# A change to a kernel

A Trainium2 kernel in raw Bass. Each change is traced through the code before it is run; then its result is given, and at the end why.

## The inputs

From the reference program:

~~~python
D_MODEL = 1024
BATCH = 1
SEQ = 512
DEPTH = 1
EPS = 1e-6
HG_HEADS = 8
HG_DK = 128
HG_DV = D_MODEL // HG_HEADS
HG_KW = HG_HEADS * HG_DK
HG_VW = HG_HEADS * HG_DV
HG_CHUNK = 32
CONV_WIDTH = D_MODEL
CONV_K = 31
IN_SIZES = (HG_KW, HG_KW, HG_VW, HG_VW, CONV_WIDTH, CONV_WIDTH, D_MODEL, D_MODEL)
IN_SPLITS = tuple(int(s) for s in np.cumsum(IN_SIZES)[:-1])
N_IN = sum(IN_SIZES)
PEER_HEADS = 8
PEER_NKEYS = 128
PEER_EXPERTS = PEER_NKEYS * PEER_NKEYS
PEER_DQ = 256
PEER_TOPK = 16
PEER_BLOCK = 128
DEPTH_2 = 2
N_MIXERS = 3
HEAD_DIM = 64
BLOCK = 128
D_FF = 4 * D_MODEL
A_HEADS = D_MODEL // HEAD_DIM
A_GROUPS = ((128, 1, 6), (512, 4, 5), (2048, 16, 5))
B_HEADS = D_MODEL // (2 * HEAD_DIM)
C_HEADS = D_MODEL // HEAD_DIM
C_KV_HEADS = 4
C_GROUP = C_HEADS // C_KV_HEADS
GRID_W = 64
ROPE_THETA = 10000.0
AXIS_ROPE_DIM = HEAD_DIM // 2
NUM_BUCKETS = 32
REL_MAX_DISTANCE = 1024
REL_BIAS_HEADS = A_HEADS
_drawn_inputs = setup_inputs
def setup_inputs(seed=0):
    out = dict(first_inputs(seed))
    for name, value in second_inputs(seed + 1).items():
        if name != "x":
            out[name + "_2"] = value
    return out
def setup_inputs(seed=0):
    import zlib
    import numpy as np
    out = dict(_drawn_inputs(seed))
    spreads = {}
    factors = {'ada_b': 2.876,
     'norm1_g': 6.731,
     'hg_norm_g': 8.0,
     'conv_b': 7.927,
     'conv_ln_g': 8.0,
     'conv_ln_b': 8.0,
     'norm2_g': 6.133,
     'norm_mix_g_2': 4.848,
     'norm_final_g_2': 8.237,
     'b_lambda_2': 4.903,
     'b_subln_g_2': 46.441,
     'norm_mlp_g_2': 3.424}
    for name, (base, spread) in spreads.items():
        noise = np.random.default_rng([zlib.crc32(name.encode()), seed]).standard_normal(out[name].shape)
        drawn = base * np.exp(spread * noise) if base else spread * noise
        out[name] = jnp.asarray(drawn.astype(out[name].dtype))
    for name, factor in factors.items():
        out[name] = (out[name] * factor).astype(out[name].dtype)
    return out
~~~

## The kernel

This version passes the check below. Parts that the changes do not touch are left out, as marked.

~~~python
import itertools
from contextlib import ExitStack, contextmanager
import numpy as np
import concourse.bass as bass
from concourse import mybir
from concourse.alu_op_type import AluOpType as ALU
P = 128
T = 512
D = 1024
KT = D // P
TT = T // P
EPS = 1e-6
HEADS = 8
CONV_K = 31
LEVELS = (64, 32, 16, 8, 4, 2, 1)
PEER_HEADS, NKEYS, TOPK = 8, 128, 16
SLOTS = PEER_HEADS * TOPK
# ... lines 18 to 23 stand in the diff
ORDER = (3, 0, 1, 2)
FIRST, HOT, BETWEEN = 24, 24, 12
U_BUFS, V_BUFS = 5, 4
LAMBDA_INIT = 0.8 - 0.6 * float(np.exp(-0.3))
NEG = -1.0e30
LOWEST = -3.0e38
STRIP = T + (TT - 1) * P
RING = 4
BANKS = 4
Q_ADA1, Q_HEADS, Q_GATES, Q_WA, Q_WB, Q_WOUT, Q_WQ, Q_PEER = 0, 2, 6, 10, 11, 12, 13, 15
Q_QKV_A, Q_WO_A, Q_MLP_A = 47, 50, 51
Q_QKV_B, Q_WO_B, Q_MLP_B, Q_END = 59, 62, 63, 71
# ... lines 36 to 45 left out
RS_HEAD, RS_LN, RS_B = 1, 9, 15
SPLIT_NORM = {0: 0, 1: 1, 3: 2, 4: 3, 5: 4, 6: 5}
# ... lines 48 to 53 stand in the diff
    def value(self):
        v = self.count
# ... lines 56 to 58 left out
    def mark(self, ins):
        ins.then_inc(self.sem, 1)
        self.count += 1
    def wait(self):
        self.eng.wait_ge(self.sem, self.value())
    def done(self, ins):
        self.mark(ins)
        self.wait()
# ... lines 67 to 72 left out
    def loop(self, n, per):
        at = self.count
        with self.eng.Fori(0, n) as i:
            self.regs.append((i, per))
            yield i
            self.regs.pop()
        assert self.count - at == per, (self.count - at, per)
        self.count = at + n * per
def build(nc, panels, xT, cols, consts, lmask, keysT, oh, rel, blam, ada_rest, u_rows, v_rows, outT, gdram, adram, btab, strips_dram):
# ... lines 82 to 84 left out
    AX = mybir.AxisListType
    v_, s_, g_, t_ = nc.vector, nc.scalar, nc.gpsimd, nc.tensor
    ctx = ExitStack()
    with ctx:
        def sb(name, shape, dt=F32):
# ... lines 90 to 95 left out
        def sem(name):
            return ctx.enter_context(nc.semaphore(name))
        ps = ctx.enter_context(nc.psum_tensor("ps", [P, 8, 512], F32))
# ... lines 99 to 103 left out
        uT, uT_r = both("uT", [P, KT, T])
        ring, ring_r = both("ring", [P, RING, KT, P])
        high_w = sb("high_w", [P, RING, KT, P], F32R)
        sq, sq_r = both("sq", [P, KT, T])
        st = sb("st", [P, 4, T])
        ms, sr, rt, rstd = (st[:, n, :] for n in range(4))
# ... lines 110 to 112 left out
        between_r = sb("between", [P, 19968 - 4 * KT * T], F32R)
        part_x = sb("part_x", [P, KT, T], F32R)
        sb("rest", [P, 27520 - 19968 - KT * T])
# ... lines 116 to 120 left out
        ident, iota = cst[:, 0:P], cst[:, P:2 * P]
        def view(at, *shape):
            n = int(np.prod(shape))
            a = arena[:, at:at + n]
            if len(shape) == 1:
                return a
            names = "abcd"[:len(shape)]
            return a.rearrange("p (" + " ".join(names) + ") -> p " + " ".join(names),
                               **{names[k]: shape[k] for k in range(1, len(shape))})
        og, cv, sga, sgb = (view(4096 * n, KT, T) for n in range(4))
        og_r, cv_r, sga_r = parts[:3]
        at = 4096
# ... lines 133 to 196 left out
        qT, kT = (view(4096 * n, KT, T) for n in range(2))
        qT_r, kT_r = parts[:2]
        vtok = view(8192, TT, D)
        pb = view(12288, 2, 2, TT, T)
# ... lines 201 to 210 stand in the diff
        nm = sb("nm", [P, 4, TT])
        rz = sb("rz", [P, 2, TT])
        zt = sb("zt", [P, 4, TT])
# ... lines 214 to 219 left out
        w_slot = [sem(f"w_slot{i}") for i in range(RING)]
        hi_ready, lo_ready = sem("hi_ready"), sem("lo_ready")
        gemm_done = sem("gemm_done")
        bank_free = [sem(f"bank_free{i}") for i in range(BANKS)]
# ... lines 224 to 233 left out
        strips_out = sem("strips_out")
# ... lines 235 to 239 left out
        lvl_done, lvl_evac, v_free = sem("lvl_done"), sem("lvl_evac"), sem("v_free")
        o_copied, osq_ready, og_ready = sem("o_copied"), sem("osq_ready"), sem("og_ready")
# ... lines 242 to 248 left out
        hot_ready, gmm_done, g_evac = (sem(n) for n in ("hot_ready", "gmm_done", "g_evac"))
# ... lines 250 to 257 left out
        vt_done, vt_sb = sem("vt_done"), sem("vt_sb")
# ... lines 259 to 271 stand in the diff
        out_done, carried = sem("out_done"), sem("carried")
# ... lines 273 to 316 left out
        def _(pe):
# ... lines 318 to 594 left out
            def attention(s, r, q_qkv, q_wo):
# ... lines 596 to 600 left out
                def token_major(j):
                    pe.wait_ge(bank_free[j % BANKS], 2 * (q_qkv + 2) + j // BANKS + 1)
                    if 8 * s + j >= 2:
                        pe.wait_ge(vt_sb, 8 * s + j - 1)
                    for tt in range(TT):
                        last = t_.transpose(ps[:, 4 + j % 2, tt * P:(tt + 1) * P], vf[:, j % 2, tt * P:(tt + 1) * P], ident)
                    last.then_inc(vt_done, 1)
                for j in range(8):
                    panel(q_qkv + 2, j, (uT_r, sq_r))
                    if j:
                        token_major(j - 1)
                token_major(7)
# ... lines 613 to 627 stand in the diff
                    for hh in range(2):
                        own = slice(64 * hh, 64 * hh + 64)
                        t_.matmul(ps[:, (2 * qt + hh) % BANKS, :], qT[own, n, qt * P:(qt + 1) * P], kT[own, n, :],
                                  start=True, stop=True).then_inc(a["lg_done"], 1)
                def turn(par, src, u, qt):
                    pe.wait_ge(a["pn_ready"], u * 4 + (qt + 1))
                    pe.wait_ge(a["pt_ready"], u * 4 + (qt + 1))
                    for kt in range(TT):
                        last = t_.transpose(ps[:, 4 + qt % 2, kt * P:(kt + 1) * P],
                                            pb[:, par, src, qt, kt * P:(kt + 1) * P], ident)
                    last.then_inc(a["tr_done"], 1)
                def weighted(n, par, hh, u, kt):
# ... lines 640 to 659 stand in the diff
                    if u:
                        pe.wait_ge(b_out, u)
                    for qt in range(TT):
                        last = t_.matmul(ps[:, 7, qt:qt + 1], sq[:, 0, qt * P:(qt + 1) * P], ones[:, 0:1], start=True, stop=True)
                    last.then_inc(stat_done, 1)
                def spread_b(u):
                    pe.wait_ge(rs_sqrt, u + RS_B + 1)
                    for qt in range(TT):
                        last = t_.matmul(ps[:, 7, qt * P:(qt + 1) * P], norm_b[:, 2, qt:qt + 1].to_broadcast([P, P]), ident,
                                         start=True, stop=True)
                    last.then_inc(b_spread, 1)
                def round_b(n):
                    for p in range(TT):
# ... lines 673 to 679 left out
                        for qt in ((), (0,), (1, 2), (3,))[p]:
                            turn(n % 2, 0, n, qt)
                        if p == 2 and n >= 2:
                            spread_b(n - 2)
                    if n == B_HEADS - 1:
# ... lines 685 to 702 stand in the diff
                                             start=True, stop=True)
                    last.then_inc(alb_done, 1)
# ... lines 705 to 727 left out
        def _(act):
# ... lines 729 to 835 left out
            def head(h, hh, q8, ahead, before=True, last=False):
# ... lines 837 to 862 left out
                for n in range(7):
# ... lines 864 to 873 left out
                    s_.activation(db[:, n % 2, :], db[:, n % 2, :], ACT.Exp).then_inc(e_ready, 1)
# ... lines 875 to 880 left out
                if not (isinstance(h, int) and h == HEADS - 1):
# ... lines 882 to 890 stand in the diff
            value_copy(Q_HEADS, 2)
            head(0, 0, Q_HEADS, 2, before=False)
            make_strips(0)
            with act.Fori(0, HEADS // 2 - 2) as i:
# ... lines 895 to 1094 left out
                down(e + 1)
                last_before(5 if s == 1 else 7, e + 2)
# ... lines 1097 to 1104 stand in the diff
                    s_.activation(vtok[:, :, j * P:(j + 1) * P], ps[:, 4 + j % 2, :].rearrange("p (a b) -> p a b", a=TT),
                                  ACT.Copy).then_inc(vt_sb, 1)
                for j in range(24):
# ... lines 1108 to 1110 left out
                        root(RS_NORM[2 if s == 0 else 5], 3 if s == 0 else 6)
                    if j == 1 and s == 0:
# ... lines 1113 to 1119 stand in the diff
                        token_major(j - 17)
                token_major(7)
                def exp(n, par, hh, qt, e=None):
                    act.wait_ge(a["nm_ready"], n * 8 + ((4 * hh + qt if e is None else e) + 1))
                    s_.activation(pb[:, par, hh, qt, :], pb[:, par, hh, qt, :], ACT.Exp, bias=nm[:, 2 * par + hh, qt:qt + 1], scale=-1.0,
                                  accum_out=zt[:, 2 * par + hh, qt:qt + 1]).then_inc(a["p_ready"], 1)
                def turned(to, u, qt):
# ... lines 1127 to 1142 stand in the diff
                    act.wait_ge(a["o_ready"], u + 2)
                    act.wait_ge(stat_done, u + RS_B)
                    s_.activation(sq[:, 0, :], sq[:, 1 + u % 2, :], ACT.Square).then_inc(bsq_ready, 1)
                def high_b(u):
                    act.wait_ge(b_out, u + 1)
                    s_.activation(kT_r[:, u, :], act_out[:, 0, :], ACT.Copy).then_inc(b_high, 1)
                def round_b(n):
                    more = n + 1 < B_HEADS
                    for e in range(2 * TT):
                        if more:
                            exp(n + 1, (n + 1) % 2, e % 2, e // 2, e)
                            if e >= 6 and n + 3 < B_HEADS:
                                strips(2 * n + 6 + e % 2, e % 2)
                        if e == TT - 1 and n:
                            copied_b(n - 1)
                        if e >= TT - 1 and e < 2 * TT - 1:
# ... lines 1159 to 1194 stand in the diff
                else:
                    strips(2, 0)
                    strips(3, 1)
# ... lines 1198 to 1216 left out
        def _(ve):
# ... lines 1218 to 1222 left out
            def carry_waits():
                ve.sem_inc(carried, 1)
# ... lines 1225 to 1672 left out
            S.wait()
            down(0, q + GROUPS - 1, 3)
            norms_2_3()
            def attention(s, q_qkv):
                a = att[s]
                if s:
                    rsqrt(RS_NORM[5], D)
# ... lines 1680 to 1693 stand in the diff
                            S.mark(v_.scalar_tensor_tensor(out=hT[:, k, :], in0=hT[:, k, :], scalar=col("final", k), in1=sr[:],
# ... lines 1695 to 1728 stand in the diff
                    S.done(v_.reciprocal(rz[:, 1, :], z[1]))
                    S.mark(v_.scalar_tensor_tensor(out=zeps[:, n, :], in0=z[0], scalar=EPS, in1=z[0], op0=ALU.mult, op1=ALU.mult))
                    S.done(v_.scalar_tensor_tensor(out=rz[:, 0, :], in0=z[0], scalar=lamc[:, 3:4], in1=rz[:, 1, :],
                                                   op0=ALU.mult, op1=ALU.mult))
                def combine_b(n, qt):
                    v_.scalar_tensor_tensor(out=pb[:, n % 2, 0, qt, :], in0=pb[:, n % 2, 1, qt, :], scalar=rz[:, 0, qt:qt + 1],
                                            in1=pb[:, n % 2, 0, qt, :], op0=ALU.mult, op1=ALU.add).then_inc(a["pn_ready"], 1)
# ... lines 1736 to 1758 left out
                def round_b(n):
                    for e in range(2 * TT):
                        if n + 1 < B_HEADS:
                            if e < 2:
                                strip_wait(n + 1, e)
# ... lines 1764 to 1770 left out
                            root_b(n - 2)
# ... lines 1772 to 1790 stand in the diff
                    S.done(v_.tensor_tensor(gm[:, 1, :], wg[:, 0, :], wg[:, 1, :], ALU.add))
                    S.done(v_.tensor_tensor(gm[:, 1, :], gm[:, 1, :], wg[:, 2, :], ALU.add))
                    S.done(v_.reciprocal(gm[:, 2, :], gm[:, 1, :]))
# ... lines 1794 to 1808 stand in the diff
                    ve.wait_ge(o_high, KT)
                    v_.tensor_tensor(qT_r[:, 7, :], qT[:, 7, :], kT_r[:, 7, :], ALU.subtract).then_inc(a["oT_ready"], 1)
                else:
                    for e in range(2 * TT):
                        if e < 2:
                            strip_wait(0, e)
# ... lines 1815 to 1831 left out
            norm(7, lambda k: col("final2", k))
# ... lines 1833 to 1839 stand in the diff
            for s in (f_ready, lvl_evac, o_copied, att[1]["o_ready"]):
                po.sem_inc(s, 1)
            def low(i, j):
                po.wait_ge(hi_ready, i * RING + (j + 1))
                g_.tensor_tensor(ring_r[:, j], ring[:, j], high_w[:, j], ALU.subtract).then_inc(lo_ready, 1)
            def second_attention():
# ... lines 1846 to 1892 stand in the diff
            at_b = 8 * (Q_WO_B - Q_HEADS) // RING
            at_gates = 8 * (Q_GATES - Q_HEADS) // RING
            with po.Fori(0, at_gates) as i:
# ... lines 1896 to 1899 left out
            for k in range(KT):
                for j in range(RING):
                    if j == 2:
                        po.wait_ge(og_high, k + 1)
                        g_.tensor_tensor(og_r[:, k, :], og[:, k, :], sq_r[:, k, :], ALU.subtract).then_inc(og_low, 1)
# ... lines 1905 to 1929 left out
            for n in range(16 * GROUPS):
                low(at_peer + n // RING, n % RING)
                if n == 14:
                    po.wait_ge(expert_ready, 1)
# ... lines 1934 to 1938 left out
                        gather_v(k)
# ... lines 1940 to 1956 stand in the diff
            low(at_b, RING - 1)
            with po.Fori(0, N_SPLIT // RING - at_b - 1) as i:
                for j in range(RING):
# ... lines 1960 to 1997 left out
    s_, t_ = np.arange(P)[:, None], np.arange(P)[None, :]
# ... lines 1999 to 2009 left out
    h0 = 0
    for g, (win, dil, nh) in enumerate(A_GROUPS):
# ... lines 2012 to 2028 left out
        args.append(nc.dram_tensor(name, a.shape, mybir.dt.from_np(a.dtype), kind="ExternalInput").ap())
# ... lines 2030 to 2032 left out
    btab = nc.dram_tensor("btab", [2, A_HEADS, 1024], F32, kind="Internal").ap()
    strips_dram = nc.dram_tensor("strips_dram", [2 * A_HEADS, P, STRIP], F32, kind="Internal").ap()
# ... lines 2035 to 2039 left out
~~~

## The check

Each version is built for the chip and then run in the instruction-level simulator with its race detector on. The run must end, and the outputs must be finite and agree with the reference within bounds. A version can fail by a data race, a semaphore race, a deadlock, NaN or inf, wrong values, a read of memory that it has not written, or a refusal by the build. The simulator fills memory that was never written with NaN and refuses most reads of bytes that still belong to an earlier tile.

## Change 1, to the kernel above

~~~diff
--- before.py
+++ after.py
@@ -18,6 +18,9 @@
 A_HEADS = 16
 A_GROUPS = ((128, 1, 6), (512, 4, 5), (2048, 16, 5))
 B_HEADS = 8
+CLASSES = 4
+NEAR = A_GROUPS[0][2] // 2
+PAIRS_A = A_HEADS // 2
 GROUPS = 16
 DENSE = T - P
 DENSE_TILES = DENSE // P
@@ -48,6 +51,14 @@
 FOLDED = (3, 4, 5, 6)
 SUMMED = {1: 0, 2: 6, 4: 20, 5: 27, 6: 34, 7: 41}
 SQUARED = {0: 0, 1: 8, 2: 16, 4: 32, 5: 40, 6: 48, 7: 56}
+def keys_of(n, qt):
+    return range(max(0, qt - 1), min(TT, qt + 2)) if n < NEAR else range(qt, qt + 1)
+def by_class(x):
+    return x.rearrange("p (i r) -> p r i", r=CLASSES)
+def classes(x):
+    return x.rearrange("p (r i) -> p r i", r=CLASSES)
+def copies_a(n, e):
+    return 8 * n + e + 1 if n < NEAR else 8 * NEAR + 2 * (n - NEAR) + e % 2 + 1
 class Steps:
     def __init__(self, eng, sem):
         self.eng, self.sem, self.count, self.regs = eng, sem, 0, []
@@ -201,10 +212,7 @@
         strip = view(20480, 2, STRIP)
         strip_b = [strip, sq[:].rearrange("p a b -> p (a b)")[:, 3 * T:3 * T + 2 * STRIP].rearrange("p (a b) -> p a b", a=2)]
         pt = view(22272, 2, TT, T)
-        staged_0 = [between_r[:, T * n:T * n + T] for n in range(6)]
-        staged_in = [[uT_r[:, n, :] for n in range(6)], [uT_r[:, 6, :], uT_r[:, 7, :]] + [sq_r[:, n, :] for n in range(3, 7)]]
         vf = view(22272, 2, T)
-        vs = view(26368, 2, TT, P)
         zs = slot[:, :, 0:A_HEADS * TT].rearrange("p a (b c) -> p a b c", c=TT)
         wg = sb("wg", [P, 3, TT])
         gm = sb("gm", [P, 4, TT])
@@ -259,13 +267,14 @@
         v_copied, v_turned = sem("v_copied"), sem("v_turned")
         g_in = [sem(f"g_in{i}") for i in range(2)]
         hid_ready = [sem(f"hid_ready{i}") for i in range(3)]
-        strip_in = [[sem(f"strip_in{s}{i}") for i in range(2 + 2 * s)] for s in range(2)]
+        strip_in = [[sem(f"strip_in{s}{i}") for i in range(4)] for s in range(2)]
         att = []
         for s in range(2):
             att.append({n: sem(f"{n}_{s}") for n in (
-                "staged", "lg_done", "nm_ready", "p_ready", "pn_ready", "tr_done", "pt_ready", "av_done",
-                "o_ready", "oT_ready", "lse", "v_staged", "zeroed")})
+                "lg_done", "nm_ready", "p_ready", "pn_ready", "tr_done", "pt_ready", "av_done",
+                "o_ready", "oT_ready", "lse")})
         al_ready, alb_done, weighed = sem("al_ready"), sem("alb_done"), sem("weighed")
+        near_lse, near_rows = sem("near_lse"), sem("near_rows")
         o_high, b_spread = sem("o_high"), sem("b_spread")
         b_high, b_out = sem("b_high"), sem("b_out")
         bsq_ready = sem("bsq_ready")
@@ -613,15 +622,64 @@
                 pe.wait_ge(vt_sb, 8 * s + 8)
                 for b in range(BANKS):
                     pe.wait_ge(bank_free[b], 2 * (q_qkv + 3))
-                def logit(n, par, hh, qt):
-                    if qt == 0:
-                        pe.wait_ge(a["staged"], n * 10 + (5 * hh + 5))
-                    if not (isinstance(n, int) and n * 8 + 4 * hh + qt < 4):
-                        pe.wait_ge(a["nm_ready"], n * 8 + (4 * hh + qt - 3))
-                    to = staged_0 if isinstance(n, int) and n == 0 else staged_in[par]
-                    q2, k2, kl = to[hh], to[2 + hh], to[4 + hh]
-                    t_.matmul(ps[:, qt, :], q2[:, qt * P:(qt + 1) * P], k2, start=True, stop=False)
-                    t_.matmul(ps[:, qt, :], q2[:, qt * P:(qt + 1) * P], kl, start=False, stop=True).then_inc(a["lg_done"], 1)
+                def logit_out(n, qt, hh):
+                    if n < NEAR:
+                        return ps[:, (2 * qt + hh) % BANKS, 0:P * len(keys_of(n, qt))]
+                    return ps[:, 2 * ((n + 1) % 2) + hh, qt * P:(qt + 1) * P]
+                def logits_a(n, qt):
+                    free = 8 * n + 2 * qt - 2 if n < NEAR else 8 * NEAR - 2 if n == NEAR else 8 * (n - 1)
+                    if free > 0:
+                        pe.wait_ge(a["nm_ready"], free)
+                    keys = keys_of(n, qt)
+                    for hh in range(2):
+                        own = slice(64 * hh, 64 * hh + 64)
+                        t_.matmul(logit_out(n, qt, hh), qT[own, n, qt * P:(qt + 1) * P], kT[own, n, keys[0] * P:(keys[-1] + 1) * P],
+                                  start=True, stop=True).then_inc(a["lg_done"], 1)
+                def turn_a(n, e):
+                    qt, hh = e // 2, e % 2
+                    pe.wait_ge(a["pn_ready"], 8 * n + e + 1)
+                    if n < NEAR:
+                        if 8 * n + e >= 2:
+                            pe.wait_ge(a["pt_ready"], 8 * n + e - 1)
+                    elif qt == 0:
+                        pe.wait_ge(a["pt_ready"], copies_a(n - 1, 6 + hh))
+                    for i in range(len(keys_of(n, qt))):
+                        to = i if n < NEAR else qt
+                        last = t_.transpose(ps[:, 4 + hh, to * P:(to + 1) * P], pb[:, n % 2, hh, qt, i * P:(i + 1) * P], ident)
+                    if n < NEAR or qt == TT - 1:
+                        last.then_inc(a["tr_done"], 1)
+                def weighted_a(n, hh):
+                    pe.wait_ge(a["pt_ready"], copies_a(n, 6 + hh))
+                    if n:
+                        pe.wait_ge(a["o_ready"], 2 * n + hh - 1)
+                    for qt in range(TT):
+                        keys = keys_of(n, qt)
+                        for kt in keys:
+                            last = t_.matmul(ps[:, 6 + hh, qt * P:(qt + 1) * P], vtok[:, kt, n * P:(n + 1) * P],
+                                             pt[:, hh, kt if n < NEAR else 0, qt * P:(qt + 1) * P],
+                                             start=(kt == keys[0]), stop=(kt == keys[-1]))
+                    last.then_inc(a["av_done"], 1)
+                def round_a(m):
+                    more = m + 1 < PAIRS_A
+                    if more:
+                        logits_a(m + 1, 0)
+                        logits_a(m + 1, 1)
+                    if m:
+                        weighted_a(m - 1, 0)
+                    if more:
+                        logits_a(m + 1, 2)
+                    if m:
+                        weighted_a(m - 1, 1)
+                    if more:
+                        logits_a(m + 1, 3)
+                    if m == PAIRS_A - 2:
+                        pe.wait_ge(near_lse, 7)
+                        for qt in range(TT):
+                            last = t_.matmul(ps[:, 2, qt * P:(qt + 1) * P], gm[:, 2, qt:qt + 1].to_broadcast([P, P]), ident,
+                                             start=True, stop=True)
+                        last.then_inc(near_rows, 1)
+                    for e in range(8):
+                        turn_a(m, e)
                 def two_logits(n, qt):
                     if n or qt >= 2:
                         pe.wait_ge(a["nm_ready"], 8 * n + 2 * qt - 2)
@@ -640,20 +698,10 @@
                     if kt == 0:
                         pe.wait_ge(a["pt_ready"], u * 4 + 6)
                         pe.wait_ge(a["o_ready"], u * 1 + 1)
-                        if s == 0:
-                            pe.wait_ge(a["v_staged"], n * 1 + 1)
-                    ins = t_.matmul(ps[:, 6 + (hh if s == 0 else 0), :], vtok[:, kt, n * P:(n + 1) * P] if s else vs[:, par, kt, :],
-                                    pt[:, hh if s == 0 else par, kt, :],
+                    ins = t_.matmul(ps[:, 6, :], vtok[:, kt, n * P:(n + 1) * P], pt[:, par, kt, :],
                                     start=(kt == 0), stop=(kt == TT - 1))
                     if kt == TT - 1:
                         ins.then_inc(a["av_done"], 1)
-                def quarters(i, c, more=True, before=True):
-                    for qt in range(TT):
-                        if more:
-                            logit(i * 2 + (c + 1) // 2, (c + 1) // 2 % 2, (c + 1) % 2, qt)
-                        if before:
-                            weighted(i * 2 + (c - 1) // 2, (c - 1) // 2 % 2, (c - 1) % 2, i * 4 + (c - 1), qt)
-                        turn(c // 2 % 2, c % 2, i * 4 + c, qt)
                 def bstat(u):
                     pe.wait_ge(rs_ms, u + RS_B)
                     pe.wait_ge(bsq_ready, u + 1)
@@ -685,18 +733,13 @@
                         bstat(n - 1)
                 if s == 0:
                     for qt in range(TT):
-                        logit(0, 0, 0, qt)
-                    quarters(0, 0, before=False)
-                    with pe.Fori(0, 3) as i:
-                        for c in range(1, 5):
-                            quarters(i, c)
-                    quarters(3, 1)
-                    quarters(3, 2)
-                    quarters(3, 3, more=False)
-                    for kt in range(TT):
-                        weighted(7, 1, 1, 15, kt)
+                        logits_a(0, qt)
+                    for m in range(PAIRS_A):
+                        round_a(m)
+                    for hh in range(2):
+                        weighted_a(PAIRS_A - 1, hh)
                     pe.wait_ge(al_ready, 1)
-                    pe.wait_ge(a["o_ready"], 18)
+                    pe.wait_ge(a["o_ready"], A_HEADS)
                     for g in range(3):
                         for qt in range(TT):
                             last = t_.matmul(ps[:, 5 + g, qt * P:(qt + 1) * P], wg[:, g, qt:qt + 1].to_broadcast([P, P]), ident,
@@ -882,9 +925,12 @@
                     ada_load(h, 4)
                     ada_load(h, 5)
             def make_strips(c):
-                act.dma_start(strips_dram[8 * c:8 * c + 8],
-                              bass.AP(tensor=btab.tensor, offset=8 * 1024 * c + P - 1, ap=[[1024, 8], [-1, P], [1, STRIP]]))\
-                   .then_inc(strips_out, 16)
+                for first, last in ((0, 2 * NEAR), (2 * NEAR, 8)) if c == 0 else ((8 * c, 8 * c + 8),):
+                    near = first < 2 * NEAR or first >= A_HEADS
+                    step, zero = (1, P - 1) if near else (CLASSES, T - 1)
+                    act.dma_start(strips_dram[first:last],
+                                  bass.AP(tensor=btab.tensor, offset=1024 * first + zero, ap=[[1024, last - first], [-step, P], [1, STRIP]]))\
+                       .then_inc(strips_out, 16)
             act.wait_ge(tab_dram, 16)
             ada_load(0, 0)
             ada_load(0, 1)
@@ -1097,8 +1143,8 @@
             def attention(s, r, q_qkv):
                 a = att[s]
                 def strips(u, hh):
-                    to, landed = (strip, strip_in[0][hh]) if s == 0 else (strip_b[u // 2 % 2], strip_in[1][u % 4])
-                    at = slice(u + s * A_HEADS, u + s * A_HEADS + 1) if isinstance(u, int) else bass.ds(u, 1)
+                    to, landed = strip_b[u // 2 % 2], strip_in[s][u % 4]
+                    at = slice(u + s * A_HEADS, u + s * A_HEADS + 1)
                     act.dma_start(to[:, hh:hh + 1, :], strips_dram[at].rearrange("u p y -> p u y")).then_inc(landed, 16)
                 def token_major(j):
                     act.wait_ge(vt_done, 8 * s + j + 1)
@@ -1113,7 +1159,7 @@
                         root(RS_NORM[3], 4)
                     if j == 2:
                         if s == 0:
-                            act.wait_ge(strips_out, 64)
+                            act.wait_ge(strips_out, 80)
                         strips(0, 0)
                         strips(1, 1)
                     if j > 16:
@@ -1127,16 +1173,56 @@
                     act.wait_ge(a["tr_done"], u * 4 + (qt + 1))
                     s_.activation(pt[:, to, :, qt * P:(qt + 1) * P],
                                   ps[:, 4 + qt % 2, :].rearrange("p (a b) -> p a b", a=TT), ACT.Copy).then_inc(a["pt_ready"], 1)
-                def exps(n, par, hh, more=True):
-                    for qt in range(TT):
-                        exp(n, par, hh, qt)
+                def exp_a(n, e):
+                    par, hh, qt = n % 2, e % 2, e // 2
+                    own = pb[:, par, hh, qt, 0:P * len(keys_of(n, qt))]
+                    act.wait_ge(a["nm_ready"], 8 * n + e + 1)
+                    s_.activation(own, own, ACT.Exp, bias=nm[:, 2 * par + hh, qt:qt + 1], scale=-1.0,
+                                  accum_out=zt[:, 2 * par + hh, qt:qt + 1]).then_inc(a["p_ready"], 1)
+                def turned_a(n, e):
+                    qt, hh = e // 2, e % 2
+                    act.wait_ge(a["tr_done"], copies_a(n, e))
+                    keys = keys_of(n, qt)
+                    if n < NEAR:
+                        s_.activation(pt[:, hh, keys[0]:keys[-1] + 1, qt * P:(qt + 1) * P],
+                                      ps[:, 4 + hh, 0:P * len(keys)].rearrange("p (a b) -> p a b", b=P), ACT.Copy).then_inc(a["pt_ready"], 1)
+                    else:
+                        s_.activation(pt[:, hh, 0, :], ps[:, 4 + hh, :], ACT.Copy).then_inc(a["pt_ready"], 1)
+                def out_a(n, hh):
+                    act.wait_ge(a["av_done"], 2 * n + hh + 1)
+                    rows = slice(64 * hh, 64 * hh + 64)
+                    to, of = qT[rows, n, :], ps[rows, 6 + hh, :]
+                    if n >= NEAR:
+                        to, of = by_class(to), classes(of)
+                    s_.activation(to, of, ACT.Copy).then_inc(a["o_ready"], 1)
+                def near_step(m):
+                    near = slice(0, 2 * NEAR)
+                    if m == 3:
+                        act.wait_ge(near_lse, 1)
+                        s_.activation(zs[:, 2, near], zs[:, 1, near], ACT.Ln).then_inc(near_lse, 1)
+                    elif m == 4:
+                        act.wait_ge(near_lse, 3)
+                        s_.activation(zs[:, 1, near], zs[:, 0, near], ACT.Exp).then_inc(near_lse, 1)
+                    elif m == 5:
+                        act.wait_ge(near_lse, 5)
+                        s_.activation(gm[:, 3, :], wg[:, 0, :], ACT.Ln, scale=1.0 / (2 * NEAR)).then_inc(near_lse, 1)
+                def round_a(m):
+                    more = m + 1 < PAIRS_A
                     if more:
-                        strips(n * 2 + (hh + 2), hh)
-                def out_a(n, hh, u):
-                    act.wait_ge(a["av_done"], u * 1 + 1)
-                    rows = slice(64 * hh, 64 * hh + 64)
-                    s_.activation(qT[rows, bass.ds(n, 1), :] if not isinstance(n, int) else qT[rows, n:n + 1, :],
-                                  ps[rows, 6 + hh, :], ACT.Copy).then_inc(a["o_ready"], 1)
+                        for e in range(4):
+                            exp_a(m + 1, e)
+                    if m:
+                        out_a(m - 1, 0)
+                        out_a(m - 1, 1)
+                    near_step(m)
+                    for e in range(8) if m < NEAR else range(6, 8):
+                        turned_a(m, e)
+                    if more:
+                        for e in range(4, 8):
+                            exp_a(m + 1, e)
+                    if m + 3 < PAIRS_A:
+                        for hh in range(2):
+                            strips(2 * m + 6 + hh, hh)
                 def copied_b(u):
                     act.wait_ge(a["av_done"], u + 1)
                     s_.activation(sq[:, 1 + u % 2, :], ps[:, 6, :], ACT.Copy).then_inc(a["o_ready"], 1)
@@ -1159,36 +1245,24 @@
                             turned(n % 2, n, e - TT + 1)
                         if e == 2 * TT - 1 and n >= 2:
                             high_b(n - 2)
-                def quarters(i, c, more=True, fetch_more=True, old=True):
-                    n, u = i * 2 + c // 2, i * 4 + c
-                    for qt in range(TT):
-                        if more:
-                            exp(i * 2 + (c + 1) // 2, (c + 1) // 2 % 2, (c + 1) % 2, qt)
-                        if qt == 0 and old:
-                            out_a(i * 2 + (c - 2) // 2, c % 2, i * 4 + (c - 2))
-                        turned(c % 2, u, qt)
-                    if more and fetch_more:
-                        strips(i * 4 + (c + 3), (c + 1) % 2)
                 for b in range(BANKS):
                     act.wait_ge(bank_free[b], 2 * (q_qkv + 3))
                 act.wait_ge(vt_sb, 8 * s + 8)
                 if s == 0:
-                    exps(0, 0, 0)
-                    quarters(0, 0, old=False)
-                    quarters(0, 1, old=False)
-                    with act.Fori(0, 2) as i:
-                        for c in range(2, 6):
-                            quarters(i, c)
-                    for c in range(2, 6):
-                        quarters(2, c, fetch_more=c < 5)
-                    quarters(3, 2, fetch_more=False)
-                    quarters(3, 3, more=False)
+                    strips(2, 0)
+                    strips(3, 1)
+                    for e in range(8):
+                        exp_a(0, e)
+                    strips(4, 0)
+                    strips(5, 1)
+                    for m in range(PAIRS_A):
+                        round_a(m)
                     act.wait_ge(a["lse"], 1)
-                    s_.activation(zs[:, 2], zs[:, 1], ACT.Ln).then_inc(a["lse"], 1)
-                    out_a(7, 0, 14)
+                    s_.activation(zs[:, 2, 2 * NEAR:A_HEADS], zs[:, 1, 2 * NEAR:A_HEADS], ACT.Ln).then_inc(a["lse"], 1)
+                    out_a(PAIRS_A - 1, 0)
                     act.wait_ge(a["lse"], 3)
-                    s_.activation(zs[:, 1], zs[:, 0], ACT.Exp).then_inc(a["lse"], 1)
-                    out_a(7, 1, 15)
+                    s_.activation(zs[:, 1, 2 * NEAR - 1:A_HEADS], zs[:, 0, 2 * NEAR - 1:A_HEADS], ACT.Exp).then_inc(a["lse"], 1)
+                    out_a(PAIRS_A - 1, 1)
                     for k in range(KT):
                         act.wait_ge(weighed, k + 1)
                         s_.activation(kT_r[:, k, :], qT[:, k, :], ACT.Copy).then_inc(o_high, 1)
@@ -1680,14 +1754,16 @@
                 for j in range(24):
                     taken(q_qkv, j)
                     bank = ps[:, j % BANKS, :]
+                    turned_to = (qT, kT, vf)[j // 8][:, j % 8 if j < 16 else j % 2, :]
+                    root_row = rstd[:]
+                    if s == 0 and j % 8 >= NEAR:
+                        turned_to, bank, root_row = classes(turned_to), by_class(bank), by_class(root_row)
                     if j < 8:
-                        ins = v_.scalar_tensor_tensor(out=qT[:, j, :], in0=bank, scalar=-0.125, in1=rstd[:], op0=ALU.mult, op1=ALU.mult)
-                    elif j < 16:
-                        ins = v_.tensor_tensor(kT[:, j - 8, :], bank, rstd[:], ALU.mult)
+                        ins = v_.scalar_tensor_tensor(out=turned_to, in0=bank, scalar=-0.125, in1=root_row, op0=ALU.mult, op1=ALU.mult)
                     else:
                         if j >= 18:
                             ve.wait_ge(vt_done, 8 * s + j - 17)
-                        ins = v_.tensor_tensor(vf[:, j % 2, :], bank, rstd[:], ALU.mult)
+                        ins = v_.tensor_tensor(turned_to, bank, root_row, ALU.mult)
                     ins.then_inc(bank_free[j % BANKS], 1)
                     if s == 0 and j == 7:
                         for k in range(KT):
@@ -1695,34 +1771,76 @@
                                                            op0=ALU.mult, op1=ALU.mult))
                         S.wait()
                 def strip_wait(n, hh):
-                    if s:
-                        ve.wait_ge(strip_in[1][2 * (n % 2) + hh], 16 * (n // 2 + 1))
-                    else:
-                        ve.wait_ge(strip_in[0][hh], n * 16 + 16)
+                    ve.wait_ge(strip_in[s][2 * (n % 2) + hh], 16 * (n // 2 + 1))
                 def unit(n, par, hh, qt, e=None):
                     e = 4 * hh + qt if e is None else e
                     ve.wait_ge(a["lg_done"], n * 8 + (e + 1))
                     carry_waits()
                     v_.tensor_tensor_reduce(out=pb[:, par, hh, qt, :], in0=ps[:, e % BANKS, :],
-                                            in1=(strip_b[par] if s else strip)[:, hh, P * (3 - qt):P * (3 - qt) + T], scale=1.0, scalar=-LOWEST,
+                                            in1=strip_b[par][:, hh, P * (3 - qt):P * (3 - qt) + T], scale=1.0, scalar=-LOWEST,
                                             op0=ALU.add, op1=ALU.min,
                                             accum_out=nm[:, 2 * par + hh, qt:qt + 1]).then_inc(a["nm_ready"], 1)
-                def scale(n, par, hh, qt):
-                    ve.wait_ge(a["p_ready"], n * 8 + (4 * hh + qt + 1))
-                    S.done(v_.reciprocal(rz[:, hh, qt:qt + 1], zt[:, 2 * par + hh, qt:qt + 1]))
-                    v_.tensor_scalar(pb[:, par, hh, qt, :], pb[:, par, hh, qt, :], rz[:, hh, qt:qt + 1], None,
-                                     ALU.mult).then_inc(a["pn_ready"], 1)
-                def head_a(n, par, hh):
-                    strip_wait(n, hh)
-                    for qt in range(TT):
-                        unit(n, par, hh, qt)
-                        if qt:
-                            scale(n, par, hh, qt - 1)
-                    scale(n, par, hh, TT - 1)
-                    h = n * 2 + hh
-                    sl = slice(h, h + 1) if isinstance(h, int) else bass.ds(h, 1)
-                    S.mark(v_.tensor_scalar(zs[:, 0, sl, :], nm[:, 2 * par + hh, :].unsqueeze(1), -1.0, None, ALU.mult))
-                    S.mark(v_.tensor_copy(zs[:, 1, sl, :], zt[:, 2 * par + hh, :].unsqueeze(1)))
+                def unit_a(n, e):
+                    par, hh, qt = n % 2, e % 2, e // 2
+                    keys = keys_of(n, qt)
+                    if n < NEAR:
+                        logits = ps[:, e % BANKS, 0:P * len(keys)]
+                        at = P * (3 - qt + keys[0])
+                        bias = strip_b[par][:, hh, at:at + P * len(keys)]
+                    else:
+                        logits = ps[:, 2 * ((n + 1) % 2) + hh, qt * P:(qt + 1) * P]
+                        bias = by_class(strip_b[par][:, hh, 0:T])[:, 0, :]
+                    ve.wait_ge(a["lg_done"], 8 * n + e + 1)
+                    carry_waits()
+                    v_.tensor_tensor_reduce(out=pb[:, par, hh, qt, 0:P * len(keys)], in0=logits, in1=bias, scale=1.0, scalar=-LOWEST,
+                                            op0=ALU.add, op1=ALU.min,
+                                            accum_out=nm[:, 2 * par + hh, qt:qt + 1]).then_inc(a["nm_ready"], 1)
+                def scales_a(n):
+                    both_heads = slice(2 * (n % 2), 2 * (n % 2) + 2)
+                    ve.wait_ge(a["p_ready"], 8 * n + 8)
+                    S.done(v_.reciprocal(rz[:], zt[:, both_heads, :]))
+                    for e in range(8):
+                        hh, qt = e % 2, e // 2
+                        own = pb[:, n % 2, hh, qt, 0:P * len(keys_of(n, qt))]
+                        v_.tensor_scalar(own, own, rz[:, hh, qt:qt + 1], None, ALU.mult).then_inc(a["pn_ready"], 1)
+                    S.mark(v_.tensor_scalar(zs[:, 0, 2 * n:2 * n + 2, :], nm[:, both_heads, :], -1.0, None, ALU.mult))
+                    S.mark(v_.tensor_copy(zs[:, 1, 2 * n:2 * n + 2, :], zt[:, both_heads, :]))
+                def near_step(m):
+                    near = 2 * NEAR
+                    if m == 2:
+                        S.wait()
+                        ve.sem_inc(near_lse, 1)
+                    elif m == 3:
+                        ve.wait_ge(near_lse, 2)
+                        S.done(v_.tensor_tensor(zs[:, 0, 0:near], zs[:, 0, 0:near], zs[:, 2, 0:near], ALU.add))
+                        S.done(v_.tensor_reduce(gm[:, 0, :], zs[:, 0, 0:near].rearrange("p h q -> p q h"), AX.X, ALU.max))
+                        v_.tensor_tensor(zs[:, 0, 0:near], zs[:, 0, 0:near], gm[:, 0, :].unsqueeze(1).broadcast_to([P, near, TT]),
+                                         ALU.subtract).then_inc(near_lse, 1)
+                    elif m == 4:
+                        ve.wait_ge(near_lse, 4)
+                        v_.tensor_reduce(wg[:, 0, :], zs[:, 1, 0:near].rearrange("p h q -> p q h"), AX.X, ALU.add).then_inc(near_lse, 1)
+                    elif m == 5:
+                        ve.wait_ge(near_lse, 6)
+                        v_.tensor_tensor(gm[:, 2, :], gm[:, 0, :], gm[:, 3, :], ALU.add).then_inc(near_lse, 1)
+                    elif m == 6:
+                        ve.wait_ge(near_rows, 1)
+                        rows = by_class(ps[:, 2, :])
+                        for r in range(CLASSES):
+                            carry_waits()
+                            S.mark(v_.tensor_tensor_reduce(out=vf[:, 0, r * P:(r + 1) * P], in0=rows[:, r, :], in1=ident, scale=1.0, scalar=0.0,
+                                                           op0=ALU.mult, op1=ALU.add, accum_out=zs[:, 0, near - 1, r:r + 1]))
+                def round_a(m):
+                    more = m + 1 < PAIRS_A
+                    if more:
+                        for hh in range(2):
+                            strip_wait(m + 1, hh)
+                        for e in range(4):
+                            unit_a(m + 1, e)
+                    scales_a(m)
+                    if more:
+                        for e in range(4, 8):
+                            unit_a(m + 1, e)
+                    near_step(m)
                 def ratio_b(n):
                     z = [zt[:, 2 * (n % 2) + hh, :] for hh in range(2)]
                     ve.wait_ge(a["p_ready"], 8 * n + 8)
@@ -1772,19 +1890,25 @@
                         if e == 2 * TT - 1 and n >= 2:
                             out_b(n - 2)
                 if s == 0:
-                    with S.loop(4, 4 * 6) as i:
-                        for par in range(2):
-                            for hh in range(2):
-                                head_a(i * 2 + par, par, hh)
+                    for hh in range(2):
+                        strip_wait(0, hh)
+                    for e in range(8):
+                        unit_a(0, e)
+                    for m in range(PAIRS_A):
+                        round_a(m)
                     S.wait()
                     ve.sem_inc(a["lse"], 1)
                     ve.wait_ge(a["lse"], 2)
-                    S.done(v_.tensor_tensor(zs[:, 0], zs[:, 0], zs[:, 2], ALU.add))
-                    S.done(v_.tensor_reduce(gm[:, 0, :], zs[:, 0].rearrange("p h q -> p q h"), AX.X, ALU.max))
-                    v_.tensor_tensor(zs[:, 0], zs[:, 0], gm[:, 0, :].unsqueeze(1).broadcast_to([P, A_HEADS, TT]), ALU.subtract).then_inc(a["lse"], 1)
+                    near = 2 * NEAR
+                    far, rest = slice(near, A_HEADS), slice(near - 1, A_HEADS)
+                    S.done(v_.tensor_tensor(zs[:, 0, far], zs[:, 0, far], zs[:, 2, far], ALU.add))
+                    S.done(v_.tensor_reduce(gm[:, 0, :], zs[:, 0, rest].rearrange("p h q -> p q h"), AX.X, ALU.max))
+                    v_.tensor_tensor(zs[:, 0, rest], zs[:, 0, rest], gm[:, 0, :].unsqueeze(1).broadcast_to([P, A_HEADS - near + 1, TT]),
+                                     ALU.subtract).then_inc(a["lse"], 1)
                     ve.wait_ge(a["lse"], 4)
-                    h0 = 0
-                    for g, (_, _, nh) in enumerate(A_GROUPS):
+                    S.done(v_.tensor_copy(wg[:, 0, :], zs[:, 1, near - 1, :]))
+                    h0 = near
+                    for g, (_, _, nh) in list(enumerate(A_GROUPS))[1:]:
                         S.done(v_.tensor_reduce(wg[:, g, :], zs[:, 1, h0:h0 + nh, :].rearrange("p h q -> p q h"), AX.X, ALU.add))
                         S.done(v_.tensor_scalar(wg[:, g, :], wg[:, g, :], 1.0 / nh, None, ALU.mult))
                         h0 += nh
@@ -1794,15 +1918,15 @@
                     S.done(v_.tensor_scalar(gm[:, 2, :], gm[:, 2, :], float(len(A_GROUPS)), None, ALU.mult))
                     v_.tensor_tensor(wg[:], wg[:], gm[:, 2, :].unsqueeze(1).broadcast_to([P, 3, TT]), ALU.mult).then_inc(al_ready, 1)
                     ve.wait_ge(alb_done, 1)
-                    ve.wait_ge(a["o_ready"], 18)
+                    ve.wait_ge(a["o_ready"], A_HEADS)
                     group_of = [g for g, (_, _, nh) in enumerate(A_GROUPS) for _ in range(nh)]
                     for k in range(KT):
                         g0, g1 = group_of[2 * k], group_of[2 * k + 1]
-                        if g0 == g1:
-                            v_.tensor_tensor(qT[:, k, :], qT[:, k, :], ps[:, 5 + g0, :], ALU.mult).then_inc(weighed, 1)
-                        else:
-                            v_.tensor_tensor(qT[0:64, k, :], qT[0:64, k, :], ps[0:64, 5 + g0, :], ALU.mult)
-                            v_.tensor_tensor(qT[64:P, k, :], qT[64:P, k, :], ps[64:P, 5 + g1, :], ALU.mult).then_inc(weighed, 1)
+                        pieces = ((slice(0, P), g0),) if g0 == g1 else ((slice(0, 64), g0), (slice(64, P), g1))
+                        for rows, g in pieces:
+                            own = by_class(qT[rows, k, :])
+                            last = v_.tensor_tensor(own, own, classes(ps[rows, 5 + g, :]), ALU.mult)
+                        last.then_inc(weighed, 1)
                         if k:
                             ve.wait_ge(o_high, k)
                             v_.tensor_tensor(qT_r[:, k - 1, :], qT[:, k - 1, :], kT_r[:, k - 1, :], ALU.subtract).then_inc(a["oT_ready"], 1)
@@ -1833,7 +1957,7 @@
         @block.gpsimd
         def _(po):
             po.sem_inc(g_evac, 1)
-            for s in (v_free, og_ready, gmm_done, att[0]["pt_ready"], att[1]["pt_ready"], att[0]["o_ready"]):
+            for s in (v_free, og_ready, gmm_done, att[1]["pt_ready"]):
                 po.sem_inc(s, 2)
             for s in bank_free:
                 po.sem_inc(s, 4)
@@ -1846,47 +1970,6 @@
                 a = att[1]
                 for u in range(B_HEADS):
                     low_b(a, u)
-            def first_attention():
-                a = att[0]
-                for b in range(BANKS):
-                    po.wait_ge(bank_free[b], 2 * Q_WO_A)
-                po.wait_ge(vt_sb, 8)
-                stage_v(a, 0)
-                po.wait_ge(lo_ready, 8 * (Q_WO_A - Q_HEADS) + RING - 1)
-                stage_halves(a, 1)
-                stage_v(a, 1)
-                for n in range(6):
-                    po.wait_ge(a["lg_done"], 8 * n + 8)
-                    stage_halves(a, n + 2)
-                    po.wait_ge(a["av_done"], 2 * n + 2)
-                    stage_v(a, n + 2)
-            def stage_halves(a, n):
-                q0, q1, k0, k1, kl0, kl1 = staged_in[n % 2] if n else staged_0
-                rows = slice(0, 64), slice(64, P)
-                done = 10 * n
-                def staged(ins):
-                    ins.then_inc(a["staged"], 1)
-                    po.wait_ge(a["staged"], done)
-                if n:
-                    po.wait_ge(a["v_staged"], n)
-                for hh in range(2):
-                    own, other = rows[hh], rows[1 - hh]
-                    q2, k2, kl = (q0, q1)[hh], (k0, k1)[hh], (kl0, kl1)[hh]
-                    if n < 3:
-                        g_.tensor_tensor(kl[other, :], kT[other, n, :], kT[other, n, :], ALU.subtract).then_inc(a["zeroed"], 1)
-                        po.wait_ge(a["zeroed"], 2 * n + hh + 1)
-                    done += 1
-                    staged(g_.tensor_copy(q2[own, :], qT[own, n, :]))
-                    done += 1
-                    staged(g_.tensor_copy(k2[own, :], kT[own, n, :]))
-                    done += 1
-                    staged(g_.tensor_copy(k2[other, :], kT[own, n, :]))
-                    done += 1
-                    staged(g_.tensor_tensor(q2[other, :], qT[own, n, :], q2[own, :], ALU.subtract))
-                    done += 1
-                    staged(g_.tensor_tensor(kl[own, :], kT[own, n, :], k2[own, :], ALU.subtract))
-            def stage_v(a, n):
-                g_.tensor_copy(vs[:, n % 2], vtok[:, :, n * P:(n + 1) * P]).then_inc(a["v_staged"], 1)
             def low_b(a, u):
                 po.wait_ge(b_high, u + 1)
                 g_.tensor_tensor(qT_r[:, u, :], act_out[:, 0, :], kT_r[:, u, :], ALU.subtract).then_inc(a["oT_ready"], 1)
@@ -1940,17 +2023,9 @@
             with po.Fori(0, at_a - at_peer - 16 * GROUPS // RING) as i:
                 for j in range(RING):
                     low(i + (at_peer + 16 * GROUPS // RING), j)
-            for j in range(RING - 1):
-                low(at_a, j)
-                if j == 0:
-                    po.wait_ge(lo_ready, 8 * (Q_WO_A - Q_HEADS) + 1)
-                    po.wait_ge(bank_free[0], 2 * Q_QKV_A + 3)
-                    stage_halves(att[0], 0)
-            first_attention()
-            low(at_a, RING - 1)
-            with po.Fori(0, at_b - at_a - 1) as i:
+            with po.Fori(0, at_b - at_a) as i:
                 for j in range(RING):
-                    low(i + (at_a + 1), j)
+                    low(i + at_a, j)
             for j in range(RING - 1):
                 low(at_b, j)
             second_attention()
~~~

### Trace

1. Hunks in order, without judgement.
   - The constants add `CLASSES = 4`, `NEAR = 3` and `PAIRS_A = 8`.
   - The helpers `keys_of`, `by_class`, `classes` and `copies_a` are new.
   - The views lose `staged_0`, `staged_in` and `vs`; `vf`, `pt` and `strip_b` stay.
   - Among semaphores, `strip_in[0]` grows to 4, the staging ones go, and `near_lse` and `near_rows` are new.
   - PE gets `logits_a` (banks 0-3), `turn_a` (4, 5), `weighted_a` (6, 7) and `round_a`, with a row broadcast into bank 2.
   - ACT changes `make_strips`, `strips`, `exp_a`, `turned_a`, `out_a`, `near_step` and `round_a`.
   - VE gets class-ordered q/k/v, `unit_a`, `scales_a`, `near_step`, `round_a` and a changed group weighting.
   - Pool loses its staging and the pre-increments of `att[0]`.

2. Strip tables. `make_strips` issues heads 0-5, 6-7, 8-15, then c=2 and c=3: five DMAs, 80 increments, which `act.wait_ge(strips_out, 80)` matches. A far strip starts at 511 with step -4, so its smallest in-row index is 511-508=3. Its largest is 511+895=1406, which runs into the next head's row; for head 15 that is row 16 of a 32-row `btab`. The bias uses y=4i, i up to 127, so index 511+4(i-p) is right for class order and never above 1019. How `btab` is filled is left out.

3. Strip slots. Are slots overwritten early? Pair 2 reuses slot 0 by `strips(4, 0)`, issued after `exp_a(0, 7)` waited for `nm_ready` 8. In round m, pair m+3 is fetched after all eight `exp_a(m + 1, e)`, whose `nm_ready` waits cover the pair leaving that slot. The `strip_wait` target `16 * (n // 2 + 1)` matches. Slot 1 lies in `sq`; it is first filled after the `bank_free` waits that end the QKV products. Closed.

4. Near logits. Pair n tile qt uses banks (2qt+hh)%4 and waits for `nm_ready` 8n+2qt-2, the previous readers of those two banks. At n=3 the wait is 22, which covers e=4,5 of pair 2 in banks 0,1. For n=4 it is 24, banks 2,3. For n=7 it is 48, and banks 0,1 were last read by pair 5. Reuse between pairs holds.

5. Far logits within a pair. Four tiles of one head share a bank, and each matmul increments `lg_done`. `unit_a(4, 0)` may read bank 2 columns 0-127 after `lg_done` 33, while `logits_a(4, 1)` writes bank 2 columns 128-255 with no wait between. The Trainium skill's PSUM page says two engines on one bank and quadrant collide even at disjoint columns. This is a bank conflict as that page describes; whether the simulator checks at bank grain is not printed.

6. Transposes and copies. Near: `turn_a` waits for `pt_ready` 8n+e-1, the copy two steps back from the same bank 4+hh. Far: the four transposes share one `tr_done`, so pair 3 adds counts 25 and 26, as `copies_a` gives (24+0+e%2+1). With the pre-increment removed, `pt_ready` starts at 0 and these counts match. `weighted_a` waits for the copy e=6+hh and for `o_ready` 2n+hh-1, the evacuation of the preceding pair. Each accumulation group finishes before the next starts in the bank.

7. `near_lse`. VE increments at m=2 (1), ACT Ln (2), VE subtract (3), ACT Exp (4), VE reduce (5), ACT Ln (6), VE add (7). Each waits for the value before its own, so there is no ambiguous wait. PE waits for 7 in round 6. Bank 2 held pair 6's logits; the VE add giving 7 follows `unit_a(6, 7)` on VE's strict FIFO, so the broadcast into bank 2 comes after those reads. No cycle appears: VE round 5 needs pair 6 logits, which PE issues in its round 5.

8. The row regrouping. Bank 2 column t holds token t's value in every partition; `rows[:, r, :]` times `ident`, summed, gives token 4p+r at partition p. That matches class order. The slice `near - 1` through 15 has 11 entries, equal to `A_HEADS - near + 1`. The values are right, but what does the product's unused output overwrite? It is `out=vf[:, 0, r * P:(r + 1) * P]`.

9. Addresses. `pt = view(22272, 2, TT, T)` covers arena columns 22272-26367. `vf = view(22272, 2, T)` covers 22272-23295. So `vf[:, 0, :]` is 22272-22783, and `pt[:, 0, 0, :]` is exactly the same 512 columns. Is `pt[:, 0, 0, :]` in use in round 6? For far pairs, `turned_a` writes `pt[:, hh, 0, :]`, so head 0 of pair 6 lands there.

10. Order in round 6.
   - VE: `unit_a(7, 0..3)`, `scales_a(6)` (raising `pn_ready` to 56), `unit_a(7, 4..7)`, then `near_step(6)`, which waits for `near_rows` 1 and writes `vf`.
   - PE: logits of pair 7, `weighted_a(5, *)`, the broadcast that gives `near_rows`, then `turn_a(6, 0..7)`. These turns wait only for `pn_ready` up to 56 and `pt_ready` of pair 5.
   - ACT: `exp_a(7, 0..3)`, `out_a(5, *)`, then `turned_a(6, 6)`, which waits for `tr_done` and writes `pt[:, 0, 0, :]`. Only afterwards does it do `exp_a(7, 4..7)`.

11. Does any wait join VE's `vf` writes and ACT's copy? `near_step(6)` waits only for `near_rows`, which precedes the transposes. Its `S.mark` count is awaited by VE alone. ACT's `turned_a(6, 6)` depends on `scales_a(6)`, which is before `near_step(6)` in VE's stream. No line orders the two. The PE read in `weighted_a(6, 0)` waits for `pt_ready` from ACT, not for VE, so it is unordered with the VE writes too. The earlier read by `weighted_a(5, 0)` is ahead of `near_rows` on PE and closes safely. A late VE write would replace pair 6's turned probabilities with masked rows.

12. Remaining places. The VE final weighting awaits `alb_done`; `o_ready` reaches 16 from 8 pairs times 2. `by_class` on qT and `classes` on PSUM are step patterns along the free axis, legal for VE. `out_a` unpermutes: PSUM class order goes to token order in qT, and the weights undergo the same mapping. Pool's `low` loop covers at_a to at_b without a gap.

13. Weighing. No deadlock, bad count or build refusal is seen. The fault certain from the printed lines is the shared arena columns of step 9: ACT and VE both write them in round 6, and PE reads them, with nothing between. The far-logit bank sharing of step 5 points to the same class and would be met earlier if checked. Wrong values would be a consequence. The forecast is a data race.

Verdict before the run: it fails with a data race (chance of passing: 6 in 100).

### Result

The version failed with a data race.

~~~text
PsumBankConflict: PSUM bank conflict (core 0): DVE READ(ps) and the earlier PE WRITE(ps) both use PSUM bank 0, partitions 0-31, and nothing orders them: the earlier instruction is PE instruction #10304 and engine DVE is only synchronized with PE instructions through #10302.
Prior Instruction I-7606 :  PE Matmult wait:S[nm_ready_0]>=22 out=[dt.float32@ps_set+128:[[4096, 128], [1, 128]]] in=[dt.float32@arena_set+5760:[[27520, 64], [1, 128]], dt.float32@arena_set+1664:[[27520, 64], [1, 128]]] start_tensor_calc=True stop_tensor_calc=True tile_size=(64, 128) tile_position=(0, 0)  update:S[lg_done_0]++1
Current Instruction I-23015 : DVE TENSOR_TENSOR_REDUCE_ADD_MIN out=[dt.float32@arena_set+16384:[[27520, 128], [1, 128]], dt.float32@nm_set+8:[[16, 128], [1, 1]]] in=[dt.float32@ps_set:[[4096, 128], [1, 128]], dt.float32@sq_set+1536:[[4096, 128], [4, 128]], 300000000000000000000000000000000000000, 1] isa_opcode=174 verify=True op_name=TENSOR_TENSOR_REDUCE_ADD_MIN rd1_en=True subdim=0 shape=CustomDveShape.TTSS imm2=0.0 row=2 perf_max=0 stateful=False 
~~~

## Trying a fix

Step 5 found it, at pair 3: PE #10304 writes `ps_set+128` while DVE, synchronized through #10302, reads bank 0. Far units must await `lg_done` 8n + 7 + hh, their bank's last matmul. Step 11's `vf` overlap is mended too: columns `3 * P:4 * P` of `pb` stay unused.

~~~diff
--- before.py
+++ after.py
@@ -1791,5 +1791,5 @@
                         logits = ps[:, 2 * ((n + 1) % 2) + hh, qt * P:(qt + 1) * P]
                         bias = by_class(strip_b[par][:, hh, 0:T])[:, 0, :]
-                    ve.wait_ge(a["lg_done"], 8 * n + e + 1)
+                    ve.wait_ge(a["lg_done"], 8 * n + (e + 1 if n < NEAR else 7 + hh))
                     carry_waits()
                     v_.tensor_tensor_reduce(out=pb[:, par, hh, qt, 0:P * len(keys)], in0=logits, in1=bias, scale=1.0, scalar=-LOWEST,
@@ -1828,5 +1828,5 @@
                         for r in range(CLASSES):
                             carry_waits()
-                            S.mark(v_.tensor_tensor_reduce(out=vf[:, 0, r * P:(r + 1) * P], in0=rows[:, r, :], in1=ident, scale=1.0, scalar=0.0,
+                            S.mark(v_.tensor_tensor_reduce(out=pb[:, 0, 0, r, 3 * P:4 * P], in0=rows[:, r, :], in1=ident, scale=1.0, scalar=0.0,
                                                            op0=ALU.mult, op1=ALU.add, accum_out=zs[:, 0, near - 1, r:r + 1]))
                 def round_a(m):
~~~

Each far bank is complete before DVE reads it, and its next writer already awaits that pair's reads. PE finishes the logits of pair m + 1 using only work of round m - 1, so the later wait closes no cycle. The scratch moves off `pt` into columns that near tiles, at most three blocks wide, never touch. The remaining risk is a later fault or wrong values from the class order in left-out lines. Chance of passing: 80 in 100.

The patched version failed with a data race.

~~~text
RaceCondition: Single-core race (core 0)
WRITE(nm) without proper synchronization with prior op READ(nm) which is DVE instruction #2926, but this WRITE is only synchronized with DVE instructions through #2925.
Prior Instruction I-23122 : DVE TensorScalarPtr out=[dt.float32@slot_set+32:[[384, 128], [1, 8]]] in=[dt.float32@nm_set:[[16, 128], [1, 8]], -1] op0=AluOpType.mult reverse0=False op1=AluOpType.bypass reverse1=False apply_transpose=False is_tensor_scalar_addr=False is_scalar_tensor_tensor=False is_tensor_tensor_scan=False negate_second_output=False  update:S[dve_step]++1
[cut]
~~~

### A second try, on top of the first

The first fault is gone; a hidden one now shows. `slot_set+32` is `zs` row 8, so DVE #2926 is `scales_a(4)` reading `nm[:, 0:2]` under `S.mark`. The next writer there is `unit_a(6, 0)` in round 5, before the `S.done` of `scales_a(5)`. Its `lg_done` leads back to `nm_ready` 40, pair 4's units, which precede #2926. Up to pair 3 the wait is 8n - 2, given by a unit that follows the read; after pairs 2 and 3 `near_step` waits on `S`. `logits_a` dropped this cover with `8 * (n - 1)`. Pair 5's read and `unit_a(7, 0)` repeat the slip. VE must await its own marks before the first unit; `S.wait()` in `round_a` covers both and leaves PE's early logits alone. The message is cut after the prior instruction.

~~~diff
--- before.py
+++ after.py
@@ -1833,4 +1833,5 @@
                     more = m + 1 < PAIRS_A
                     if more:
+                        S.wait()
                         for hh in range(2):
                             strip_wait(m + 1, hh)
~~~

`S.wait()` awaits marks already issued on VE, which depend on no later instruction, so it cannot deadlock and changes no count. It orders both `nm` and `zt` reads of the preceding `scales_a` before the next pair's first unit. The `rz` rewrite is already covered through `p_ready`. The regrouping in round 6 and the final weighting have not been shown to run yet, so another hidden race or wrong values remain possible. Chance of passing: 82 in 100.

The patched version passed the check.

The pass confirms the `lg_done` and `nm` orders; it was not run on a chip. No run tested the `pb` scratch alone. `S.wait()` cures the `nm` fault but runs in seven rounds, and only rounds 5 and 6 lacked cover. VE gives up reading a far bank while PE fills it. The forecast's "using only work of round m - 1" holds for far pairs only: near `logits_a(n, 2)` waits for `nm_ready` 8n + 2, units of the same pair and round.

## Why change 1 failed

The Trainium skill's PSUM page gives the rule: a TensorE write and a VectorE read of one bank and quadrant collide even at disjoint columns when they overlap in time, so a chip could go wrong here too. Before the change each query tile had its own bank, `ps[:, qt, :]`, complete at its `lg_done` count.

The second rule is that, with no explicit drain between, a marked read is ordered before a later write only once its mark, or the increment of a later compute step of that engine, has been awaited. In `head_a` the `S.done` inside the next head's `scale` calls gave that before `nm` came round again.

The trace in hindsight. Step 5 found the mechanism, with pair 4 in bank 2; the checker met pair 3 in bank 0, and its report settles the step's doubt about bank grain. Step 13 then leaned on another cause: "The fault certain from the printed lines is the shared arena columns". That overlap of step 9 is real by the printed views, but it lies in round 6, later than the report. The patched version moves that output into unused `pb` columns; no run tests the overlap alone.

The trace follows the reuse of banks, strips and `pt`, but not of `nm`, where the second race lay. Step 7 rests on VE order for bank 2, and the patched version passed without a further wait there.

To carry over. When several matmul outputs are packed into one PSUM bank, check that every write to that bank in the quadrants that the reader touches is ordered before the read or after it, not only the write of the columns it reads. When waits between engines are changed, check also which reuse of small buffers the old ones covered.
